# A change to a kernel

A Trainium2 kernel in raw Bass. Each change is traced through the code before it is run; then its result is given, and at the end why.

## The inputs

From the reference program:

~~~python
D_MODEL = 1024
BATCH = 1
SEQ = 1024
DEPTH = 1
CHUNK = 64
Q_BLOCK = 128
HEAD_DIM = 64
SB_WIDTH = 3 * D_MODEL // 8
SB_HEADS = SB_WIDTH // HEAD_DIM
RW_WIDTH = 3 * D_MODEL // 8
RW_HEADS = RW_WIDTH // HEAD_DIM
RW_DECAY_RANK = 32
RW_A_RANK = 32
RW_GATE_RANK = 64
RW_GN_EPS = 64e-5
RW_SPLIT = (RW_WIDTH, RW_WIDTH, RW_WIDTH, RW_DECAY_RANK, RW_A_RANK, RW_GATE_RANK)
RW_IN_WIDTH = sum(RW_SPLIT)
GLA_VAL_WIDTH = D_MODEL // 4
GLA_KEY_WIDTH = GLA_VAL_WIDTH // 2
GLA_DV = 64
GLA_HEADS = GLA_VAL_WIDTH // GLA_DV
GLA_DK = GLA_KEY_WIDTH // GLA_HEADS
GLA_GATE_RANK = 16
GLA_GATE_NORMALIZER = 16.0
GLA_SPLIT = (GLA_KEY_WIDTH, GLA_KEY_WIDTH, GLA_VAL_WIDTH, GLA_GATE_RANK, GLA_VAL_WIDTH)
GLA_IN_WIDTH = sum(GLA_SPLIT)
MIX_WIDTH = SB_WIDTH + RW_WIDTH + GLA_VAL_WIDTH
IN_WIDTH = 3 * SB_WIDTH + RW_IN_WIDTH + GLA_IN_WIDTH
D_FF = 4 * D_MODEL
EPS = 1e-6
kernel_name = 'hybrid_sb_rwkv7_gla_block'
_drawn_inputs = setup_inputs
def setup_inputs(seed: int = 0) -> dict:
    key = jax.random.key(seed)
    ks = jax.random.split(key, 26)
    f32 = jnp.float32
    L = DEPTH
    def nrm(k, shape, scale):
        return jax.random.normal(k, shape, f32) * scale
    def gain(k, shape):
        return 1.0 + 0.05 * jax.random.normal(k, shape, f32)
    return {
        'x': nrm(ks[0], (BATCH, SEQ, D_MODEL), 1.0),
        'pre_mix_g': gain(ks[1], (L, D_MODEL)),
        'w_in': nrm(ks[2], (L, D_MODEL, IN_WIDTH), D_MODEL ** -0.5),
        'sb_norm_g': gain(ks[3], (L, SB_WIDTH)),
        'rw_mu': jax.random.uniform(ks[4], (L, RW_IN_WIDTH), f32, 0.2, 0.8),
        'rw_w0': jax.random.uniform(ks[5], (L, RW_WIDTH), f32, -5.0, 1.0),
        'rw_w_up': nrm(ks[6], (L, RW_DECAY_RANK, RW_WIDTH), 0.5 * RW_DECAY_RANK ** -0.5),
        'rw_a0': nrm(ks[7], (L, RW_WIDTH), 0.1),
        'rw_a_up': nrm(ks[8], (L, RW_A_RANK, RW_WIDTH), 0.5 * RW_A_RANK ** -0.5),
        'rw_g_up': nrm(ks[9], (L, RW_GATE_RANK, RW_WIDTH), RW_GATE_RANK ** -0.5),
        'rw_k_k': 0.85 + 0.05 * jax.random.normal(ks[10], (L, RW_WIDTH), f32),
        'rw_k_a': gain(ks[11], (L, RW_WIDTH)),
        'rw_r_k': nrm(ks[12], (L, RW_WIDTH), 0.1),
        'rw_gn_g': gain(ks[13], (L, RW_WIDTH)),
        'rw_gn_b': nrm(ks[14], (L, RW_WIDTH), 0.01),
        'gla_gate_up': nrm(ks[15], (L, GLA_GATE_RANK, GLA_KEY_WIDTH), GLA_GATE_RANK ** -0.5),
        'gla_gate_b': nrm(ks[16], (L, GLA_KEY_WIDTH), 0.5),
        'gla_norm_g': gain(ks[17], (L, GLA_VAL_WIDTH)),
        'w_out': nrm(ks[18], (L, MIX_WIDTH, D_MODEL), MIX_WIDTH ** -0.5),
        'post_mix_g': gain(ks[19], (L, D_MODEL)),
        'pre_ffn_g': gain(ks[20], (L, D_MODEL)),
        'w_ff1': nrm(ks[21], (L, D_MODEL, D_FF), D_MODEL ** -0.5),
        'w_ff2': nrm(ks[22], (L, D_FF, D_MODEL), D_FF ** -0.5),
        'post_ffn_g': gain(ks[23], (L, D_MODEL)),
    }
def setup_inputs(seed=0):
    import zlib
    import numpy as np
    out = dict(_drawn_inputs(seed))
    spreads = {}
    factors = {'rw_w_up': 5.736,
     'rw_a0': 3.247,
     'rw_k_k': 4.828,
     'rw_k_a': 3.16,
     'rw_gn_g': 3.516,
     'rw_gn_b': 8.0,
     'gla_norm_g': 4.149}
    for name, (base, spread) in spreads.items():
        noise = np.random.default_rng([zlib.crc32(name.encode()), seed]).standard_normal(out[name].shape)
        drawn = base * np.exp(spread * noise) if base else spread * noise
        out[name] = __import__('jax').numpy.asarray(drawn.astype(out[name].dtype))
    for name, factor in factors.items():
        out[name] = (out[name] * factor).astype(out[name].dtype)
    return out
~~~

## The kernel

This version passes the check below. Parts that the changes do not touch are left out, as marked.

~~~python
from contextlib import ExitStack
import concourse.bass as bass
from concourse import mybir
ALU = mybir.AluOpType
ACT = mybir.ActivationFunctionType
AX = mybir.AxisListType
F32 = mybir.dt.float32
F32R = mybir.dt.float32r
U32 = mybir.dt.uint32
P = 128
D = 1024
T = 1024
KB = D // P
TB = T // P
HALF = 512
NH = T // HALF
SBW = 384
RWW = 384
PAIRS = 3
IN_W = 3216
MIX = 1024
# ... lines 22 to 39 left out
class Region:
    def __init__(self, nc, stack, tag):
        self.nc, self.stack, self.tag = nc, stack, tag
        self.semaphores, self.numbers = ExitStack(), []
        stack.callback(self.clear)
    def sb(self, name, shape, dt=F32):
        return self.stack.enter_context(self.nc.sbuf_tensor(f"{self.tag}_{name}", shape, dt))
    def bank(self, name, cols=HALF):
        return self.stack.enter_context(self.nc.psum_tensor(f"{self.tag}_ps_{name}", [P, cols], F32))
    def sem(self, name):
        got = self.semaphores.enter_context(self.nc.semaphore(f"{self.tag}_{name}"))
        self.numbers.append(got.num)
        return got
    def clear(self):
        if self.numbers:
            runs = []
            for n in sorted(self.numbers):
                if runs and runs[-1].stop == n:
                    runs[-1] = range(runs[-1].start, n + 1)
                else:
                    runs.append(range(n, n + 1))
            with self.nc.Block() as block:
                @block.sync
                def _(sp):
                    for run in runs:
                        sp.sem_clear(run)
# ... lines 66 to 71 stand in the diff
        self.xt, self.sq, self.ss = r.sb("xt", [P, TB, D]), r.sb("sq", [P, D]), r.sb("ss", [P, TB])
        self.raw = [r.sb(f"raw{s}", [P, KB, P]) for s in range(2)]
        self.x_in = [r.sem(f"x_in{j}") for j in range(TB)]
        self.w_in = [r.sem(f"w_in{s}") for s in range(2)]
        self.squared = r.sem("squared")
        self.x_d = x.rearrange("b (j p) d -> (b j) p d", p=P)
        self.w_d = w_in.rearrange("l (k p) n -> p (l k) n", p=P)
    def load(self, sp, tiles):
        for j in tiles:
            sp.dma_start(self.xt[:, j, :], self.x_d[j]).then_inc(self.x_in[j], 16)
    def load_weights(self, sp):
        for s in range(2):
            sp.dma_start(self.raw[s][:], self.w_d[:, :, s * P:(s + 1) * P]).then_inc(self.w_in[s], 16)
# ... lines 85 to 91 left out
def constants(nc, con, args, first=None):
    ident, masks = con["ident"], con["masks"]
    m = {name: masks[:, n, :] for n, name in enumerate(MASKS)}
    levels = con["levels"]
    with ExitStack() as st:
# ... lines 97 to 100 left out
        loaded, zeroed, filled = r.sem("loaded"), r.sem("zeroed"), r.sem("filled")
        turned, made, cut = r.sem("turned"), r.sem("made"), r.sem("cut")
        block = st.enter_context(nc.Block())
        @block.sync
        def _(sp):
# ... lines 106 to 108 left out
            for name, n in PARAMS:
                at = COL[name]
                sp.dma_start(rows[at:at + n, :],
                             args[name].rearrange("l (n p) -> (l n) p", p=P)).then_inc(loaded, 16)
# ... lines 113 to 115 left out
        if first:
            @block.scalar
            def _(act):
                first.square(act)
        @block.gpsimd
        def _(pool):
            pool.memset(ident[:], 0.0).then_inc(zeroed, 1)
# ... lines 123 to 126 left out
            pool.memset(m["ones"], 1.0).then_inc(made, 1)
# ... lines 128 to 144 left out
            for n in range(6):
                if n >= 1:
                    pool.wait_ge(cut, 2 * n)
                blocks(same[n % 2][:], 2 << n)
        @block.tensor
        def _(pe):
            pe.wait_ge(loaded, 16 * len(PARAMS))
            pe.wait_ge(filled, 1)
            pe.transpose(colp[:, 0:P], rows[:], ident[:]).then_inc(turned, 1)
        @block.vector
        def _(dve):
            SELECTS = 5 + 6
            for n in range(6):
                dve.wait_ge(made, SELECTS + 2 * (n + 1))
                before = ident[:] if n == 0 else same[(n - 1) % 2][:]
                dve.tensor_tensor(levels[:, n, :], same[n % 2][:], before, ALU.subtract).then_inc(cut, 1)
                dve.wait_ge(cut, 2 * n + 1)
                dve.tensor_tensor(levels[:, n, :], levels[:, n, :], m["above"], ALU.mult).then_inc(cut, 1)
            done = 12
            for name, a, b, op in (("up16", "same16", "above", ALU.mult), ("up64", "same64", "above", ALU.mult),
                                   ("upd64", "same64", "from_diag", ALU.mult),
                                   ("low16", "same16", "below", ALU.mult),
                                   ("low64", "same64", "same32", ALU.subtract),
                                   ("low32", "same32", "same16", ALU.subtract),
                                   ("low64", "low64", "below", ALU.mult),
                                   ("low32", "low32", "below", ALU.mult)):
# ... lines 171 to 176 stand in the diff
    ident, col = con["ident"], con["col"]
    PAIRED = IN_W // (2 * P)
    REST = IN_W - PAIRED * 2 * P
    NARROW = REST - P
    with ExitStack() as st:
        r = Region(nc, st, "prj")
        xt, ss, raw, w_in_s, w_d = first.xt, first.ss, first.raw, first.w_in, first.w_d
        rs = r.sb("rs", [P, TB])
        hH, hL = r.sb("hH", [P, KB, T], F32R), r.sb("hL", [P, KB, T], F32R)
        wH = [r.sb(f"wH{s}", [P, KB, P], F32R) for s in range(2)]
        wL = [r.sb(f"wL{s}", [P, KB, P], F32R) for s in range(2)]
# ... lines 188 to 190 left out
        rooted, scaled = r.sem("rooted"), r.sem("scaled")
        rdone = r.sem("rdone")
        turned, high, low = r.sem("turned"), r.sem("high"), r.sem("low")
        w_high, w_low = [r.sem(f"w_high{s}") for s in range(2)], [r.sem(f"w_low{s}") for s in range(2)]
        multiplied = [r.sem(f"mul{s}") for s in range(2)]
        ev0, ev1 = [r.sem(f"ev0_{s}") for s in range(2)], [r.sem(f"ev1_{s}") for s in range(2)]
        stored = [r.sem(f"stored{s}") for s in range(2)]
        block = st.enter_context(nc.Block())
        @block.sync
        def _(sp):
            for s in range(2):
                sp.sem_inc(stored[s], 16)
            def load(s, i, at, n):
                sp.wait_ge(w_high[s], i + 1)
                sp.wait_ge(w_low[s], i + 1)
                sp.dma_start(raw[s][:, :, 0:n], w_d[:, :, bass.ds(at, n)]).then_inc(w_in_s[s], 16)
            def store(s, i, at, n):
                sp.wait_ge(ev0[s], i + 2)
                sp.wait_ge(ev1[s], i + 2)
                sp.dma_start(proj[bass.ds(at, n), :], stage[s][0:n, :]).then_inc(stored[s], 16)
# ... lines 211 to 224 left out
        def _(act):
# ... lines 226 to 230 left out
            for g in range(KB * NH):
                kb, h = g // NH, g % NH
                act.wait_ge(turned, g + 1)
                act.activation(hH[:, kb, h * HALF:(h + 1) * HALF], tbank[g % 4][:], ACT.Copy,
                               scale=col[:, COL["pre_mix_g"] + kb:COL["pre_mix_g"] + kb + 1]).then_inc(high, 1)
            def block_work(s, i, n):
                act.wait_ge(w_in_s[s], i * 16 + 16)
                act.wait_ge(multiplied[s], i + 1)
                act.copy(wH[s][:, :, 0:n], raw[s][:, :, 0:n]).then_inc(w_high[s], 1)
            def take(s, i, n):
                act.wait_ge(multiplied[s], i + 2)
                act.wait_ge(stored[s], i * 16 + 16)
                act.copy(stage[s][0:n, 0:HALF], bank[s][0][0:n, :]).then_inc(ev0[s], 1)
# ... lines 244 to 255 left out
        def _(dve):
# ... lines 257 to 260 left out
            dve.tensor_scalar(rs[:], ss[:], 1.0 / D, EPS, ALU.mult, ALU.add).then_inc(rdone, 1)
# ... lines 262 to 266 left out
            for g in range(KB * NH):
                kb, h = g // NH, g % NH
                dve.wait_ge(high, g + 1)
                hs = slice(h * HALF, (h + 1) * HALF)
                dve.scalar_tensor_tensor(hL[:, kb, hs], tbank[g % 4][:],
                                         col[:, COL["pre_mix_g"] + kb:COL["pre_mix_g"] + kb + 1],
                                         hH[:, kb, hs].bitcast(F32), ALU.mult, ALU.subtract).then_inc(low, 1)
            def split_low(s, i, n):
                dve.wait_ge(w_high[s], i + 2)
                dve.wait_ge(multiplied[s], i + 1)
                dve.tensor_tensor(wL[s][:, :, 0:n], raw[s][:, :, 0:n], wH[s][:, :, 0:n].bitcast(F32),
                                  ALU.subtract).then_inc(w_low[s], 1)
            def take(s, i, n):
                dve.wait_ge(multiplied[s], i + 2)
                dve.wait_ge(stored[s], i * 16 + 16)
                dve.tensor_copy(stage[s][0:n, HALF:T], bank[s][1][0:n, :]).then_inc(ev1[s], 1)
# ... lines 283 to 294 left out
        def _(pe):
# ... lines 296 to 298 left out
            for g in range(KB * NH):
                kb, h = g // NH, g % NH
                if g >= 4:
                    pe.wait_ge(low, g - 3)
# ... lines 303 to 306 left out
            pe.wait_ge(low, KB * NH)
            def products(s, i, n):
# ... lines 309 to 311 left out
                for h in range(NH):
                    hs = slice(h * HALF, (h + 1) * HALF)
                    for kb in range(KB):
                        for q, (w, a) in enumerate(((wL, hH), (wH, hL), (wH, hH))):
                            m = pe.matmul(bank[s][h][0:n, :] if n == P else bank[s][h][:, :],
                                          w[s][:, kb, 0:P], a[:, kb, hs],
                                          start=(kb == 0 and q == 0), stop=(kb == KB - 1 and q == 2))
                m.then_inc(multiplied[s], 1)
            with pe.Fori(0, PAIRED) as i:
                for s in range(2):
                    products(s, i, P)
            products(0, PAIRED, P)
# ... lines 324 to 336 stand in the diff
        ss = r.sb("ss", [P, TB, 4])
        bank = [r.bank(f"b{i}") for i in range(4)]
        tbank = [r.bank(f"tb{i}") for i in range(4)]
        raw_in = [r.sem(f"raw_in{s}") for s in range(4)]
        gains = r.sem("gains")
        x_in = [r.sem(f"x_in{s}") for s in range(2)]
        high, low = r.sem("high"), r.sem("low")
        multiplied, kept, squared = r.sem("multiplied"), r.sem("kept"), r.sem("squared")
        mean, root, inv = r.sem("mean"), r.sem("root"), r.sem("inv")
        added, squared1 = r.sem("added"), r.sem("squared1")
        mean1, root1, inv1 = r.sem("mean1"), r.sem("root1"), r.sem("inv1")
        normed, turned, hhigh, hlow, stored = (r.sem("normed"), r.sem("turned"), r.sem("hhigh"),
# ... lines 349 to 357 stand in the diff
            width = T if kind == "m" else HALF
            src = raw[n % 4][:, 0:width]
            if kind == "m":
                return src, mH[:, k, :], mL[:, k, :]
            return src, wH[:, k, :], wL[:, k, :]
        @block.sync
        def _(sp):
            for n, (kind, k) in enumerate(pieces):
                if n >= 4:
                    sp.wait_ge(low, n - 3)
                if kind == "m":
                    sp.dma_start(raw[n % 4][:], m_d[k]).then_inc(raw_in[n % 4], 16)
                else:
                    c = int(kind[1]) * HALF
                    sp.dma_start(raw[n % 4][:, 0:HALF], w_d[k][:, c:c + HALF]).then_inc(raw_in[n % 4], 16)
                if n == 3:
                    sp.dma_start(postB[:], broadcast_rows(post_g)).then_inc(gains, 16)
                    sp.dma_start(preB[:], broadcast_rows(pre_g)).then_inc(gains, 16)
            sp.wait_ge(low, len(pieces))
# ... lines 377 to 384 left out
            sp.wait_ge(added, TB)
            sp.dma_start(x1_d[TB - 1], xt[(TB - 1) % 2][:]).then_inc(stored, 16)
            sp.wait_ge(stored, 16 * TB)
        @block.scalar
# ... lines 389 to 395 stand in the diff
            def residual(j):
                ys = y[j % 2]
                act.wait_ge(kept, j + 1)
                if j == 0:
                    act.wait_ge(low, len(pieces))
                if j >= 2:
                    act.wait_ge(turned, 2 * j - 2)
                act.activation(ys[:, 0:HALF], half0[:, j, :], ACT.Square,
                               accum_out=ss[:, j, 0:1]).then_inc(squared, 1)
                act.wait_ge(multiplied, TB + j + 1)
                act.activation(ys[:, HALF:D], bank[j % 4][:], ACT.Square,
# ... lines 407 to 409 left out
            def normed_rows(j):
# ... lines 411 to 414 left out
                for b in range(2):
                    act.wait_ge(turned, 2 * j + b + 1)
                    act.copy(hH[:, 4 * b:4 * b + 4, j * P:(j + 1) * P],
                             tbank[(2 * j + b) % 4][:].rearrange("p (k t) -> p k t", k=4)).then_inc(hhigh, 1)
            for j in range(TB + 1):
                if j < TB:
                    residual(j)
                if j:
# ... lines 423 to 436 stand in the diff
            dve.wait_ge(gains, 32)
            def residual(j):
                ys, xs = y[j % 2], xt[j % 2]
                s0, s1 = ss[:, j, 0:1], ss[:, j, 1:2]
# ... lines 441 to 443 left out
                dve.tensor_scalar(s0, s0, 1.0 / D, EPS, ALU.mult, ALU.add).then_inc(mean, 1)
# ... lines 445 to 447 left out
                dve.scalar_tensor_tensor(ys[:, 0:HALF], half0[:, j, :], s0, postB[:, 0:HALF],
                                         ALU.mult, ALU.mult).then_inc(inv, 1)
                dve.scalar_tensor_tensor(ys[:, HALF:D], bank[j % 4][:], s0, postB[:, HALF:D],
# ... lines 451 to 454 left out
            def normed_rows(j):
                s2 = ss[:, j, 2:3]
                dve.wait_ge(squared1, j + 1)
                dve.tensor_scalar(s2, s2, 1.0 / D, EPS, ALU.mult, ALU.add).then_inc(mean1, 1)
# ... lines 459 to 463 left out
            def take_low(j):
                for b in range(2):
                    dve.wait_ge(hhigh, 2 * j + b + 1)
                    dst = slice(4 * b, 4 * b + 4)
                    dve.tensor_tensor(hL[:, dst, j * P:(j + 1) * P],
                                      tbank[(2 * j + b) % 4][:].rearrange("p (k t) -> p k t", k=4),
                                      hH[:, dst, j * P:(j + 1) * P].bitcast(F32), ALU.subtract).then_inc(hlow, 1)
# ... lines 471 to 477 left out
        def _(pe):
            def product(half, j):
                n = half * TB + j
                b = bank[j % 4]
                if half == 0 and j >= 4:
                    pe.wait_ge(kept, j - 3)
                if half == 1 and j >= 4:
# ... lines 485 to 496 stand in the diff
                for b in range(2):
                    n = 2 * j + b
                    if n >= 4:
                        pe.wait_ge(hlow, n - 3)
                    for k in range(4):
                        kb = 4 * b + k
                        i = pe.transpose(tbank[n % 4][:, k * P:(k + 1) * P],
                                         y[j % 2][:, kb * P:(kb + 1) * P], ident[:])
# ... lines 505 to 513 left out
def feed_forward(nc, con, x1, w1, w2, post_g, hH, hL, out):
    FB = 4
    NE = DFF // (FB * P)
    with ExitStack() as st:
# ... lines 518 to 531 left out
        w1_in = [r.sem(f"w1_in{s}") for s in range(2)]
        w2_in = [r.sem(f"w2_in{s}") for s in range(2)]
        w1_high, w1_low = [r.sem(f"w1_high{s}") for s in range(2)], [r.sem(f"w1_low{s}") for s in range(2)]
        w2_high, w2_low = r.sem("w2_high"), r.sem("w2_low")
        hidden = [r.sem(f"hidden{s}") for s in range(2)]
        rectified, squared, g_high, g_low = r.sem("rectified"), r.sem("squared"), r.sem("g_high"), r.sem("g_low")
        summed, added, cleared, used = r.sem("summed"), r.sem("added"), r.sem("cleared"), r.sem("used")
        gains, x_in = r.sem("gains"), [r.sem(f"x_in{s}") for s in range(2)]
        ysq, mean, root, inv, final = r.sem("ysq"), r.sem("mean"), r.sem("root"), r.sem("inv"), r.sem("final")
        stored = r.sem("stored")
# ... lines 542 to 549 left out
        def _(sp):
            sp.dma_start(postB[:], broadcast_rows(post_g)).then_inc(gains, 16)
# ... lines 552 to 585 left out
        def _(act):
            for s in range(2):
                act.sem_inc(w1_high[s], 1)
            def split1(s, use):
                act.wait_ge(w1_in[s], use * 16 + 16)
                act.wait_ge(hidden[s], use + 1)
                act.copy(w1H[s][:], raw1[s][:]).then_inc(w1_high[s], 1)
            def split2(i, e):
# ... lines 594 to 596 left out
                act.copy(w2H[:, i, :], raw2[i % 2][:]).then_inc(w2_high, 1)
# ... lines 598 to 627 left out
        def _(pool):
            pool.memset(acc[:], 0.0).then_inc(cleared, 1)
        @block.vector
        def _(dve):
# ... lines 632 to 637 left out
            def split1(s, use):
                dve.wait_ge(w1_high[s], use + 2)
                dve.wait_ge(hidden[s], use + 1)
                dve.tensor_tensor(w1L[s][:], raw1[s][:], w1H[s][:].bitcast(F32), ALU.subtract).then_inc(w1_low[s], 1)
            def split2(i, e):
                dve.wait_ge(w2_high, e * FB + i + 1)
                dve.tensor_tensor(w2L[:, i, :], raw2[i % 2][:], w2H[:, i, :].bitcast(F32),
                                  ALU.subtract).then_inc(w2_low, 1)
            for s in range(2):
                split1(s, 0)
            def slice_work(e, last):
                for i in range(FB):
                    for m in W2_AT[i]:
                        split2(m, e)
                    for h in range(NH):
# ... lines 653 to 657 left out
                        dve.tensor_tensor(gL[:, i, hs], g32[:], gH[:, i, hs].bitcast(F32),
                                          ALU.subtract).then_inc(g_low, 1)
# ... lines 660 to 672 left out
            def finish(j):
# ... lines 674 to 677 left out
                dve.tensor_scalar(s0, s0, 1.0 / D, EPS, ALU.mult, ALU.add).then_inc(mean, 1)
# ... lines 679 to 689 left out
        def _(pe):
# ... lines 691 to 730 left out
def rwkv(nc, con, args, proj, mixed):
    ident, col = con["ident"], con["col"]
    mask = {name: con["masks"][:, n, :] for n, name in enumerate(MASKS)}
# ... lines 734 to 739 left out
    with ExitStack() as st:
        r = Region(nc, st, "rw")
        raw = {n: r.sb(f"raw_{n}", [P, T + 1]) for n in "rkv"}
        low_raw, low = r.sb("low_raw", [P, T + 1]), r.sb("low", [P, T])
# ... lines 744 to 772 left out
        def s(name):
            if name not in sems:
                sems[name] = r.sem(name)
# ... lines 776 to 791 left out
        LAST = PAIRS - 1
# ... lines 793 to 795 left out
        def _(sp):
            sp.sem_inc(s("stored"), 16)
            sp.dma_start(low_raw[:, 1:T + 1], proj[RW_LOW:RW_LOW + P, :]).then_inc(low_in, 16)
            def load(k, reused):
                if reused:
                    sp.wait_ge(s("pre_w"), k)
                    sp.wait_ge(s("pre_a"), k)
                for part_, p0, p1 in (("rw_w_up", 0, 32), ("rw_a_up", 32, 64)):
                    sp.dma_start(up[p0:p1, :], args[part_].rearrange("l p n -> (l p) n")[:, bass.ds(k * P, P)]
                                 ).then_inc(s("in_up"), 16)
                for n, at in (("k", RW_K), ("r", RW_R), ("v", RW_V)):
                    if reused:
                        sp.wait_ge(s("shift_" + n), k)
                    sp.dma_start(raw[n][:, 1:T + 1], proj[bass.ds(k * P + at, P), :]).then_inc(s("in_" + n), 16)
            def finish(i):
                sp.wait_ge(s("mixed"), i + 1)
                sp.sem_inc(s("sp_passed"), 1)
                sp.dma_start(mixed[bass.ds(i * P + SBW, P), :], out).then_inc(s("stored"), 16)
# ... lines 814 to 841 left out
            sp.wait_ge(s("stored"), 16 * PAIRS + 16)
        @block.gpsimd
        def _(pool):
# ... lines 845 to 874 left out
        def _(act):
# ... lines 876 to 998 left out
        def _(dve):
# ... lines 1000 to 1181 left out
        def _(pe):
# ... lines 1183 to 1205 left out
            def turn(n, k):
                src, made = {"a": (b[8], "at"), "b": (b[6], "bt"), "k": (b[10], "kt"), "v": (vs_, "shift_v")}[n]
# ... lines 1208 to 1380 left out
def gla(nc, con, args, proj, mixed):
    ident, col, levels = con["ident"], con["col"], con["levels"]
# ... lines 1383 to 1386 left out
    with ExitStack() as st:
# ... lines 1388 to 1410 left out
        def s(name):
            if name not in sems:
                sems[name] = r.sem(name)
# ... lines 1414 to 1418 left out
        def _(sp):
            sp.dma_start(gd[:], proj[GLA_GD:GLA_GD + 16, :]).then_inc(s("in_gd"), 16)
            sp.dma_start(gate_up[:], args["gla_gate_up"].rearrange("l p n -> (l p) n")).then_inc(s("in_gd"), 16)
            for dst, at, n, name in LOADS:
                sp.dma_start(dst[:], proj[at:at + n, :]).then_inc(s("in_" + name), 16)
            for n in range(2):
                sp.wait_ge(s("mixed"), n + 1)
                sp.dma_start(mixed[SBW + RWW + n * P:SBW + RWW + (n + 1) * P, :], result[n][:]).then_inc(s("stored"), 16)
            sp.wait_ge(s("stored"), 32)
        @block.gpsimd
        def _(pool):
            pool.memset(start[:], 1.0).then_inc(s("ones"), 1)
            pool.wait_ge(s("ones"), 1)
# ... lines 1432 to 1443 left out
        def _(act):
# ... lines 1445 to 1492 left out
            for n in range(4):
                act.wait_ge(s("o_mm"), n + 1)
                act.copy(O[:, 2 * n:2 * n + 2, :], banks[n][:].rearrange("p (j v) -> p j v", v=WV)).then_inc(s("o"), 1)
# ... lines 1496 to 1499 left out
            for m in range(2):
                for h in range(NH):
                    act.wait_ge(s("back"), 2 * m + h + 1)
                    act.activation(result[m][:, h * HALF:(h + 1) * HALF], banks[4 + 2 * m + h][:], ACT.Copy,
                                   scale=col[:, COL["gla_norm_g"] + m:COL["gla_norm_g"] + m + 1]).then_inc(s("gained"), 1)
        @block.vector
        def _(dve):
# ... lines 1507 to 1520 left out
            dve.tensor_tensor(c3(kout[:]), c3(cum[:])[:, :, C - 1:C].to_broadcast([P, NC, C]), c3(cum[:]),
                              ALU.subtract).then_inc(s("to_last"), 1)
            def differences(n):
# ... lines 1524 to 1531 left out
                dve.tensor_tensor(d[:, :, 1, :], cu[:, :, 1, :], mid, ALU.subtract).then_inc(s("diff"), 1)
# ... lines 1533 to 1607 left out
            for m in range(2):
                w("gained", 2 * m + 2)
                dve.tensor_tensor(result[m][:], result[m][:], sg[m][:], ALU.mult).then_inc(s("mixed"), 1)
        @block.tensor
        def _(pe):
# ... lines 1613 to 1676 left out
            for m_ in range(2):
                for h in range(2):
                    for jj in range(4):
                        j = 4 * h + jj
# ... lines 1681 to 1689 stand in the diff
    CAP = float(2 ** 60)
    UNITS = []
    for c in range(QC):
        for kb in range(PER * (c + 1) - 1, -1, -1):
# ... lines 1694 to 1696 left out
    NZ, AHEAD = 4, 2
    with ExitStack() as st:
        r = Region(nc, st, "sb")
# ... lines 1700 to 1705 left out
        SP = [r.sb(f"SP{n}", [P, HALF]) for n in range(4)]
        R = [[r.sb(f"R{h}{n}", [P, HALF]) for n in range(2)] for h in range(2)]
        W = [r.sb(f"W{n}", [P, HALF]) for n in range(4)]
        tri, ones = r.sb("tri", [P, P]), r.sb("ones", [P, P])
# ... lines 1710 to 1716 left out
        def s(name):
            if name not in sems:
                sems[name] = r.sem(name)
            return sems[name]
# ... lines 1721 to 1726 stand in the diff
            h, c, kb, off, first = UNITS[u]
            return slice(off, HALF)
        @block.sync
        def _(sp):
            sp.sem_inc(s("stored"), 16)
            def load(i, reused):
                if reused:
                    sp.wait_ge(s("k"), i * 2)
                    sp.wait_ge(s("q"), i * 2)
                    sp.wait_ge(s("v_mm"), i * 2)
                for h in range(2):
                    for half in range(2):
                        rows = slice(DH * half, DH * half + DH)
                        sp.dma_start(kd[h][rows, :], proj[bass.ds(i * P + SB_K + DH * h, DH), :]).then_inc(s("in_k"), 16)
                        sp.dma_start(qd[h][rows, :], proj[bass.ds(i * P + SB_Q + DH * h, DH), :]).then_inc(s("in_q"), 16)
                sp.dma_start(vp[:], proj[bass.ds(i * P + SB_V, P), :]).then_inc(s("in_v"), 16)
            def store(i):
                sp.wait_ge(s("mixed"), i * 2 + 2)
                sp.sem_inc(s("sp_passed"), 1)
                sp.dma_start(mixed[bass.ds(i * P, P), :], outT[:]).then_inc(s("stored"), 16)
            load(0, False)
# ... lines 1748 to 1753 stand in the diff
        def _(pool):
            def units(i, later):
                nth = [0, 0]
                for u in range(NU):
                    h, c, kb, off, first = UNITS[u]
                    new, old = R[h][(nth[h] + 1) % 2], R[h][nth[h] % 2]
                    nth[h] += 1
                    pool.wait_ge(s("sp"), i * NU + u + 1)
                    if u >= 4 or later:
                        pool.wait_ge(s("tri_mm"), i * NU + u - 1)
                    if kb > 0:
                        if first:
                            pool.sem_inc(s("pool_passed"), 1)
                            pool.tensor_copy(new[:, off:], SP[u % 4][:, off:]).then_inc(s("sum"), 1)
                        else:
                            pool.wait_ge(s("sum"), i * NU + u - 1)
                            pool.tensor_tensor(new[:, off:], old[:, off:], SP[u % 4][:, off:], ALU.add
                                               ).then_inc(s("sum"), 1)
                        if off:
                            pool.memset(new[:, off - P:off], 0.0)
                    else:
                        pool.sem_inc(s("sum"), 1)
                    if kb >= PER * c:
                        pool.wait_ge(s("weight"), i * NU + u + 1)
                        pool.sem_inc(s("pool_passed"), 1)
                        w = W[u % 4][:, off:off + P]
                        pool.affine_select(out=w, in_=w, compare_op=ALU.is_gt, fill=0.0, base=0,
                                           pattern=[[1, P]], channel_multiplier=-1)
                    pool.drain().then_inc(s("cut"), 1)
# ... lines 1783 to 1786 left out
        def _(act):
            def split(i, h, later):
                act.wait_ge(s("in_k"), i * 64 + 64)
                act.wait_ge(s("in_q"), i * 64 + 64)
                if later:
                    act.wait_ge(s("z"), i * NU)
                act.copy(kS[h][:], kd[h][:]).then_inc(s("k_high"), 1)
                act.activation(qH[h][:], qd[h][:], ACT.Copy, scale=DH ** -0.5).then_inc(s("q_high"), 1)
# ... lines 1795 to 1808 left out
            def gain(i):
                act.wait_ge(s("gain"), i + 1)
                act.wait_ge(s("stored"), i * 16 + 16)
                for n in range(2):
                    act.wait_ge(s("back"), i * 2 + n + 1)
                    act.activation(outT[:, n * HALF:(n + 1) * HALF], BACK[n][:], ACT.Copy, scale=small_gain[:]
                                   ).then_inc(s("mixed"), 1)
            def units(i, later, last):
                for n in range(2):
                    act.wait_ge(s("v_mm"), i * 2 + n + 1)
                    act.copy(vn[:, 4 * n:4 * n + 4, :], Z[n][:].rearrange("p (j f) -> p j f", f=P)).then_inc(s("v"), 1)
                def exp_of_z(u):
                    act.wait_ge(s("z"), i * NU + u + 1)
                    if u >= 4 or later:
                        act.wait_ge(s("sp"), i * NU + u - 3)
                    act.activation(E[u % 4][:, span(u)], Z[u % NZ][:, span(u)], ACT.Exp).then_inc(s("exp"), 1)
                def log_of_e(u):
                    act.wait_ge(s("capped"), i * NU + u + 1)
                    act.activation(E[u % 4][:, span(u)], E[u % 4][:, span(u)], ACT.Ln, bias=1.0).then_inc(s("log"), 1)
                def weight(u):
                    act.wait_ge(s("tri_mm"), i * NU + u + 1)
                    if u >= 4 or later:
                        act.wait_ge(s("v_mul"), i * NU + u - 3)
                    act.activation(W[u % 4][:, span(u)], Z[u % NZ][:, span(u)], ACT.Exp).then_inc(s("weight"), 1)
                for u in range(-AHEAD, NU):
                    if u + AHEAD < NU:
                        exp_of_z(u + AHEAD)
                    if u >= 0:
                        weight(u)
                    if u + AHEAD < NU:
# ... lines 1839 to 1844 stand in the diff
                        root(i - 1)
                    if later and u == BACK_AT:
                        gain(i - 1)
                take_outputs(i)
            act.preload_act_table_set(EXP_LN)
            for h in range(2):
                split(0, h, False)
            units(0, False, False)
            with act.Fori(1, LAST) as i:
                units(i, True, False)
            units(LAST, True, True)
            square(LAST)
            root(LAST)
            gain(LAST)
        @block.vector
        def _(dve):
            dve.tensor_scalar(tri[:], mask["to_diag"], -1.0, None, ALU.mult)
            dve.tensor_scalar(ones[:], mask["ones"], -1.0, None, ALU.mult).then_inc(s("signs"), 1)
            def split(i):
                for h in range(2):
                    dve.wait_ge(s("k_high"), i * 2 + h + 1)
                    dve.tensor_tensor(kS[h][DH:P, :], kd[h][DH:P, :], kS[h][DH:P, :].bitcast(F32), ALU.subtract
                                      ).then_inc(s("k"), 1)
                    dve.wait_ge(s("q_high"), i * 2 + h + 1)
                    dve.scalar_tensor_tensor(qL[h][:], qd[h][:], DH ** -0.5, qH[h][:].bitcast(F32),
                                             ALU.mult, ALU.subtract).then_inc(s("q"), 1)
            def mean(i):
                dve.tensor_copy(small_gain[:], col[:, bass.ds(i + COL["sb_norm_g"], 1)]).then_inc(s("gain"), 1)
                dve.wait_ge(s("osq"), i + 1)
                dve.tensor_reduce(small[:, 0, :], osq[:].rearrange("p j (h v) -> p (j h) v", v=DH), AX.X, ALU.add
                                  ).then_inc(s("ssum"), 1)
                dve.wait_ge(s("ssum"), i + 1)
                dve.tensor_scalar(small[:, 0, :], small[:, 0, :], 1.0 / DH, EPS, ALU.mult, ALU.add).then_inc(s("mean"), 1)
            def scale(i):
                dve.wait_ge(s("root"), i * 2 + 2)
# ... lines 1880 to 1886 stand in the diff
                                      ).then_inc(s("capped"), 1)
                def softplus(u):
                    h, c, kb, off, first = UNITS[u]
                    dve.wait_ge(s("log"), i * NU + u + 1)
                    if u >= 4 or later:
                        dve.wait_ge(s("tri_mm"), i * NU + u - 3)
                        dve.wait_ge(s("sum"), i * NU + u - 3)
                    diag = kb >= PER * c
                    m = dve.tensor_tensor(SP[u % 4][:, span(u)], Z[u % NZ][:, span(u)], E[u % 4][:, span(u)], ALU.max)
                    if diag:
                        m.then_inc(s("diag"), 1)
                        D = sum(1 for x in UNITS[:u + 1] if x[2] >= PER * x[1])
                        dve.wait_ge(s("diag"), i * ND + D)
                        w = SP[u % 4][:, off:off + P]
                        m = dve.tensor_tensor(w, w, mask["above"], ALU.mult)
                    m.then_inc(s("sp"), 1)
# ... lines 1903 to 1917 stand in the diff
        def _(pe):
            pe.wait_ge(s("signs"), 1)
            def back(i):
                pe.wait_ge(s("normed"), i + 1)
                for n in range(2):
                    for j in range(4):
                        m = pe.transpose(BACK[n][:, j * P:(j + 1) * P], O[:, 4 * n + j, :], ident[:])
                    m.then_inc(s("back"), 1)
            def units(i, later):
                pe.wait_ge(s("in_v"), i * 16 + 16)
                if later:
                    pe.wait_ge(s("weight"), i * NU)
                for n in range(2):
                    for j in range(4):
                        m = pe.transpose(Z[n][:, j * P:(j + 1) * P], vp[:, (4 * n + j) * P:(4 * n + j + 1) * P], ident[:])
# ... lines 1933 to 1944 left out
                nth = [0, 0]
                def sums(u):
# ... lines 1947 to 1952 left out
                    if not first:
                        pe.wait_ge(s("cut"), i * NU + u - 1)
# ... lines 1955 to 1957 left out
                def values(u):
                    h, c, kb, off, first = UNITS[u]
                    pe.wait_ge(s("cut"), i * NU + u + 1)
# ... lines 1961 to 1963 left out
                    if later and (h, c) == (0, 1) and first:
                        pe.wait_ge(s("mixed"), i * 2)
# ... lines 1966 to 1971 left out
                for u in range(-AHEAD, NU + 1):
# ... lines 1973 to 1978 left out
                    if later and u == BACK_AT:
                        back(i - 1)
            units(0, False)
            with pe.Fori(1, PAIRS) as i:
                units(i, True)
            pe.wait_ge(s("o"), PAIRS * 4)
            back(LAST)
def hybrid_block(nc, args, out):
    proj = nc.dram_tensor("projected", [IN_W, T], F32, kind="Internal").ap()
    mixed = nc.dram_tensor("mixed", [MIX, T], F32, kind="Internal").ap()
# ... lines 1989 to 1995 stand in the diff
            with ExitStack() as rows:
                first = Rows(nc, rows, args["x"], args["w_in"])
                constants(nc, con, args, first)
# ... lines 1999 to 2008 stand in the diff
        "w_out", "post_mix_g", "pre_ffn_g", "w_ff1", "w_ff2", "post_ffn_g"]
def kernel(**inputs):
    import numpy as np
    import concourse.bacc as bacc
    from concourse.bass_utils import run_bass_kernel_spmd
    nc = bacc.Bacc("TRN2", target_bir_lowering=False, num_devices=1)
    arrays, args = {}, {}
    for name in _INS:
        a = np.ascontiguousarray(inputs[name])
        arrays[f"in_{name}"] = a
        args[name] = nc.dram_tensor(f"in_{name}", a.shape, mybir.dt.from_np(a.dtype), kind="ExternalInput").ap()
    out = nc.dram_tensor("out_x", [1, T, D], F32, kind="ExternalOutput").ap()
    hybrid_block(nc, args, out)
    r = run_bass_kernel_spmd(nc, [arrays], core_ids=[0])
    return r.results[0]["out_x"]
~~~

## The check

Each version is built for the chip and then run in the instruction-level simulator with its race detector on. The run must end, and the outputs must be finite and agree with the reference within bounds. A version can fail by a data race, a semaphore race, a deadlock, NaN or inf, wrong values, a read of memory that it has not written, or a refusal by the build. The simulator fills memory that was never written with NaN and refuses most reads of bytes that still belong to an earlier tile.

## Change 1, to the kernel above

~~~diff
--- before.py
+++ after.py
@@ -66,6 +66,7 @@
         self.semaphores.close()
 MASKS = ("ones", "above", "from_diag", "below", "to_diag", "same16", "same32", "same64",
          "up16", "up64", "upd64", "low16", "low32", "low64")
+SB_MASKS = ("ones", "to_diag", "above")
 class Rows:
     def __init__(self, nc, stack, x, w_in):
         r = Region(nc, stack, "rows")
@@ -171,6 +172,8 @@
                 dve.wait_ge(cut, done)
                 dve.tensor_tensor(m[name], m[a], m[b], op).then_inc(cut, 1)
                 done += 1
+            for n, name in enumerate(SB_MASKS):
+                dve.tensor_copy(con["sb_masks"][:, n, :], m[name]).then_inc(cut, 1)
             dve.wait_ge(turned, 1)
             dve.tensor_copy(con["col"][:], colp[:, 0:P]).then_inc(cut, 1)
 def projection(nc, con, first, proj):
@@ -324,13 +327,36 @@
             products(1, PAIRED, NARROW)
 def broadcast_rows(ap, n=P):
     return ap.to_broadcast((n, ap.shape[1]))
-def output_projection(nc, con, x, mixed, w_out, post_g, pre_g, x1, hH, hL):
+class Ahead:
+    def __init__(self, nc, stack, mixed, w_out, hH, hL):
+        r = Region(nc, stack, "ahead")
+        self.wH, self.wL = r.sb("wH", [P, KB, HALF], F32R), r.sb("wL", [P, KB, HALF], F32R)
+        self.raw = [r.sb(f"raw{s}", [P, D]) for s in range(2)]
+        self.raw_in = [r.sem(f"raw_in{s}") for s in range(2)]
+        self.high, self.low = r.sem("high"), r.sem("low")
+        self.m_d = mixed.rearrange("(k p) t -> k p t", p=P)
+        self.w_d = w_out.rearrange("l (k p) n -> (l k) p n", p=P)
+        self.pieces = ([(self.m_d[k], T, hH[:, k, :], hL[:, k, :]) for k in range(SBW // P, KB)]
+                       + [(self.w_d[k][:, 0:HALF], HALF, self.wH[:, k, :], self.wL[:, k, :]) for k in range(KB)])
+    def load(self, sp):
+        for n, (src, width, _, _) in enumerate(self.pieces):
+            if n >= 2:
+                sp.wait_ge(self.low, n - 1)
+            sp.dma_start(self.raw[n % 2][:, 0:width], src).then_inc(self.raw_in[n % 2], 16)
+    def split_high(self, act, n):
+        _, width, h, _ = self.pieces[n]
+        act.wait_ge(self.raw_in[n % 2], 16 * (n // 2 + 1))
+        act.copy(h, self.raw[n % 2][:, 0:width]).then_inc(self.high, 1)
+    def split_low(self, dve, n):
+        _, width, h, l = self.pieces[n]
+        dve.wait_ge(self.high, n + 1)
+        dve.tensor_tensor(l, self.raw[n % 2][:, 0:width], h.bitcast(F32), ALU.subtract).then_inc(self.low, 1)
+def output_projection(nc, con, ahead, x, post_g, pre_g, x1, hH, hL):
     ident = con["ident"]
     with ExitStack() as st:
         r = Region(nc, st, "out")
         raw = [r.sb(f"raw{s}", [P, D]) for s in range(4)]
-        mH, mL = r.sb("mH", [P, KB, T], F32R), r.sb("mL", [P, KB, T], F32R)
-        wH, wL = r.sb("wH", [P, KB, D // 2], F32R), r.sb("wL", [P, KB, D // 2], F32R)
+        mH, mL, wH, wL, m_d, w_d = hH, hL, ahead.wH, ahead.wL, ahead.m_d, ahead.w_d
         half0 = r.sb("half0", [P, TB, HALF])
         y, xt = raw[0:2], raw[2:4]
         postB, preB = r.sb("postB", [P, D]), r.sb("preB", [P, D])
@@ -349,9 +375,8 @@
                                                r.sem("hlow"), r.sem("stored"))
         x_d = x.rearrange("b (j p) d -> (b j) p d", p=P)
         x1_d = x1.rearrange("(j p) d -> j p d", p=P)
-        m_d = mixed.rearrange("(k p) t -> k p t", p=P)
-        w_d = w_out.rearrange("l (k p) n -> (l k) p n", p=P)
-        pieces = [("m", k) for k in range(KB)] + [("w0", k) for k in range(KB)] + [("w1", k) for k in range(KB)]
+        NM = SBW // P
+        pieces = [("m", k) for k in range(NM)] + [("w1", k) for k in range(KB)]
         block = st.enter_context(nc.Block())
         def piece(n):
             kind, k = pieces[n]
@@ -389,7 +414,7 @@
         def _(act):
             for n in range(len(pieces)):
                 act.wait_ge(raw_in[n % 4], 16 * (n // 4 + 1))
-                if n == 2 * KB:
+                if n == NM:
                     act.wait_ge(multiplied, TB)
                 src, dst, _ = piece(n)
                 act.copy(dst, src).then_inc(high, 1)
@@ -423,14 +448,14 @@
                     normed_rows(j - 1)
         @block.vector
         def _(dve):
-            for n in range(2 * KB):
+            for n in range(NM):
                 dve.wait_ge(high, n + 1)
                 src, h, l = piece(n)
                 dve.tensor_tensor(l, src, h.bitcast(F32), ALU.subtract).then_inc(low, 1)
             for j in range(TB):
                 dve.wait_ge(multiplied, j + 1)
                 dve.tensor_copy(half0[:, j, :], bank[j % 4][:]).then_inc(kept, 1)
-            for n in range(2 * KB, 3 * KB):
+            for n in range(NM, len(pieces)):
                 dve.wait_ge(high, n + 1)
                 src, h, l = piece(n)
                 dve.tensor_tensor(l, src, h.bitcast(F32), ALU.subtract).then_inc(low, 1)
@@ -485,12 +510,15 @@
                     pe.wait_ge(normed, j - 3)
                 if half == 1 and j == 0:
                     pe.wait_ge(kept, TB)
-                for k in range(KB):
-                    if j == 0:
-                        pe.wait_ge(low, (half + 1) * KB + k + 1)
+                order = list(range(NM, KB)) + list(range(NM)) if half == 0 else list(range(KB))
+                for nth, k in enumerate(order):
+                    if j == 0 and half == 0 and k < NM:
+                        pe.wait_ge(low, k + 1)
+                    if j == 0 and half == 1:
+                        pe.wait_ge(low, NM + k + 1)
                     for q, (m, w) in enumerate(((mL, wH), (mH, wL), (mH, wH))):
                         i = pe.matmul(b[:], m[:, k, j * P:(j + 1) * P], w[:, k, :],
-                                      start=(k == 0 and q == 0), stop=(k == KB - 1 and q == 2))
+                                      start=(nth == 0 and q == 0), stop=(nth == KB - 1 and q == 2))
                 i.then_inc(multiplied, 1)
             def turn(j):
                 pe.wait_ge(normed, j + 1)
@@ -1681,9 +1709,9 @@
                         m = pe.transpose(banks[4 + 2 * m_ + h][:, jj * P:(jj + 1) * P],
                                          O[:, j, m_ * P:(m_ + 1) * P], ident[:])
                     m.then_inc(s("back"), 1)
-def stick_breaking(nc, con, args, proj, mixed):
+def stick_breaking(nc, con, args, proj, mixed, ahead=None):
     ident, col = con["ident"], con["col"]
-    mask = {name: con["masks"][:, n, :] for n, name in enumerate(MASKS)}
+    mask = {name: con["sb_masks"][:, n, :] for n, name in enumerate(SB_MASKS)}
     DH = 64
     QC = T // HALF
     PER = HALF // P
@@ -1721,6 +1749,7 @@
         ND = sum(1 for x in UNITS if x[2] >= PER * x[1])
         LAST = PAIRS - 1
         SQUARE_AT, MEAN_AT, ROOT_AT, SCALE_AT, BACK_AT = 0, 3, 2, 5, 6
+        SPLIT_AT = BACK_AT + 2
         BACK = (OB[0][1], OB[1][1])
         block = st.enter_context(nc.Block())
         def span(u):
@@ -1748,6 +1777,8 @@
             with sp.Fori(0, LAST) as i:
                 load(i + 1, True)
                 store(i)
+            if ahead:
+                ahead.load(sp)
             store(LAST)
             sp.wait_ge(s("stored"), 16 * PAIRS + 16)
         @block.gpsimd
@@ -1839,6 +1870,8 @@
                         log_of_e(u + AHEAD)
                     elif not last:
                         split(i + 1, u + AHEAD - NU, True)
+                    if last and ahead and 0 <= u - SPLIT_AT < len(ahead.pieces):
+                        ahead.split_high(act, u - SPLIT_AT)
                     if later and u == SQUARE_AT:
                         square(i - 1)
                     if later and u == ROOT_AT:
@@ -1880,7 +1913,7 @@
                 o3 = O[:].rearrange("p j (h v) -> p (j h) v", v=DH)
                 dve.tensor_tensor(o3, o3, small[:, 1, :].unsqueeze(2).to_broadcast([P, 2 * TB, DH]), ALU.mult
                                   ).then_inc(s("normed"), 1)
-            def units(i, later):
+            def units(i, later, last=False):
                 def cap(u):
                     dve.wait_ge(s("exp"), i * NU + u + 1)
                     dve.tensor_scalar(E[u % 4][:, span(u)], E[u % 4][:, span(u)], CAP, None, ALU.min
@@ -1903,15 +1936,19 @@
                 for u in range(NU):
                     cap(u)
                     softplus(u)
+                    if last and ahead and 0 <= u - AHEAD - SPLIT_AT < len(ahead.pieces):
+                        ahead.split_low(dve, u - AHEAD - SPLIT_AT)
                     if later and u == MEAN_AT:
                         mean(i - 1)
                     if later and u == SCALE_AT:
                         scale(i - 1)
             split(0)
             units(0, False)
-            with dve.Fori(1, PAIRS) as i:
+            with dve.Fori(1, LAST) as i:
                 split(i)
                 units(i, True)
+            split(LAST)
+            units(LAST, True, last=True)
             mean(LAST)
             scale(LAST)
         @block.tensor
@@ -1989,7 +2026,8 @@
     x1 = nc.dram_tensor("x_after_mixers", [T, D], F32, kind="Internal").ap()
     with ExitStack() as st:
         r = Region(nc, st, "all")
-        con = {"ident": r.sb("ident", [P, P]), "col": r.sb("col", [P, P])}
+        con = {"ident": r.sb("ident", [P, P]), "col": r.sb("col", [P, P]),
+               "sb_masks": r.sb("sb_masks", [P, len(SB_MASKS), P])}
         with ExitStack() as mixers:
             m = Region(nc, mixers, "mix")
             con["masks"], con["levels"] = m.sb("masks", [P, len(MASKS), P]), m.sb("levels", [P, 6, P])
@@ -1999,10 +2037,11 @@
                 projection(nc, con, first, proj)
             rwkv(nc, con, args, proj, mixed)
             gla(nc, con, args, proj, mixed)
-            stick_breaking(nc, con, args, proj, mixed)
         hH, hL = r.sb("hH", [P, KB, T], F32R), r.sb("hL", [P, KB, T], F32R)
-        output_projection(nc, con, args["x"], mixed, args["w_out"], args["post_mix_g"], args["pre_ffn_g"],
-                          x1, hH, hL)
+        with ExitStack() as output:
+            ahead = Ahead(nc, output, mixed, args["w_out"], hH, hL)
+            stick_breaking(nc, con, args, proj, mixed, ahead)
+            output_projection(nc, con, ahead, args["x"], args["post_mix_g"], args["pre_ffn_g"], x1, hH, hL)
         feed_forward(nc, con, x1, args["w_ff1"], args["w_ff2"], args["post_ffn_g"], hH, hL, out)
 _INS = ["x", "pre_mix_g", "w_in", "sb_norm_g", "rw_mu", "rw_w0", "rw_w_up", "rw_a0", "rw_a_up", "rw_g_up",
         "rw_k_k", "rw_k_a", "rw_r_k", "rw_gn_g", "rw_gn_b", "gla_gate_up", "gla_gate_b", "gla_norm_g",
~~~

### Trace

1. Hunks in order.
 - `SB_MASKS`: three names.
 - `constants`: three DVE copies into `con["sb_masks"]`, each incrementing `cut`.
 - `Ahead`: new `wH`, `wL`, two `raw` slots, semaphores `raw_in[2]`, `high`, `low`; 13 pieces (mixed blocks 3..7, w_out left halves 0..7).
 - `output_projection`: `mH, mL` become `hH, hL`; `wH, wL` come from `ahead`; pieces shrink to 3 + 8 = 11; ACT, DVE and PE indices and the start/stop order change.
 - `stick_breaking`: masks from `sb_masks`; SP calls `ahead.load`; ACT and DVE split pieces in the last pair; the DVE loop is peeled.
 - `hybrid_block`: allocation order; `stick_breaking` leaves the mixers scope.

2. Who writes `sb_masks`, and from complete sources? Sources are "ones", "to_diag" and "above", made on Pool. The DVE has passed `dve.wait_ge(made, SELECTS + 2 * (n + 1))` with n = 5, so made ≥ 23, past the 11 that `SELECTS` counts. The mask list in the same program changes only the up/low names. Extra `cut` increments come after every printed wait: Pool needs at most 10, and the DVE's waits precede them. The three names match the printed uses in `stick_breaking` (`to_diag`, `ones`, `above`). Readers run in a later Block.

3. Is the mixed data ready for `ahead`? Blocks 3..7 are rows 384..1023. `rwkv` writes rows 384..767 and SP ends with `sp.wait_ge(s("stored"), 16 * PAIRS + 16)`; `gla` writes 768..1023 and waits 32. The Trainium skill's DMA page makes the full completion count the proof of landing, and both waits are for the full count. `stick_breaking` itself stores rows 0..383, disjoint from the loads in flight.

4. Slot reuse in `Ahead.load`. Piece 0 and 1 load freely. Piece 2 waits low ≥ 1, so split_low(0) is done, and it had waited high ≥ 1: both readers of raw[0] are finished. Piece 7 waits low ≥ 6 (piece 5, the same slot 1). Piece 12 waits low ≥ 11 (piece 10). On one `raw_in` semaphore only one DMA is ever in flight, and the waits 16*(n//2+1) run 16, 16, 32, ..., 112 for n = 12. No mix of increments can satisfy them.

5. Do all 13 pieces get split? `SPLIT_AT` = 8. With 4 + 8 key blocks per head and two heads, NU = 24 (the loop over h is among the left-out lines, but `h` takes 0 and 1). ACT handles u = 8..20; the DVE handles u = 10..22. Both ranges lie inside 0..23.

6. Can the new waits form a cycle? SP reaches `ahead.load` after store(1), which needs mixed ≥ 4. That comes from gain(1), issued by ACT at u = 6 of the last pair, before the first split_high at u = 8. gain(1) needs back(1), PE at u = 6, after the DVE's scale(1) at u = 5. So SP is free in time.
 Middle, n = 5: ACT at u = 13 waits for raw piece 5, hence low ≥ 4, that is split_low(3), on the DVE at u = 13 after cap(13) and softplus(13). Those need exp(13) and log(13), issued by ACT at u = 11. softplus(13) also needs tri_mm and sum through unit 9; Pool's possible wait for weight(9) is met by ACT at u = 9. split_low(3) needs high ≥ 4, issued by ACT at u = 11. Everything is earlier on ACT.
 Conversely the DVE at split_low(5), u = 15, waits high 6 from ACT at u = 13, whose log(15) needs capped(15), which the DVE issues before that split. weight(13) needs sp(13), also earlier.
 Last, n = 12: ACT u = 20 needs low ≥ 11 from the DVE at u = 20, which needs ACT u ≤ 18. Then store(LAST) waits mixed 6 from gain(LAST), which needs stored ≥ 48: 16 plus stores 0 and 1. The chain closes without a loop.

7. Peeled DVE loop: `dve.Fori(1, LAST)` runs i = 1, then `split(LAST)` and `units(LAST, True, last=True)` with i = 2, so the pairs are 0, 1, 2 as before. `mean(LAST)` already took an integer. `ACT` takes the same shape.

8. Does `output_projection` read finished `hH`, `hL`, `wH`, `wL` for blocks 3..7? product(0,0) runs k = 3,4,5,6,7 with no wait, since those writes belong to the previous Block. The last `low` increment has no waiter, so this rests on the Block's end joining the engines. The base relies on that too: the final `con["col"]` copy in `constants` increments `cut` with no later printed wait and is read in later Blocks. Blocks 0..2 are waited for with low ≥ k+1. start falls on nth = 0 (k = 3), stop on nth = 7 (k = 2): one clear and eight accumulated blocks per bank.

9. Piece counters: n = 0..2 are m blocks, 3..10 are w1. ACT at n == 3 waits `multiplied` ≥ 8 before overwriting `wH`, so all half-0 products are past; the DVE writes `wL` only after high ≥ 4. PE in half 1 waits low ≥ 4..11, matching the eight w1 pieces. SP pieces 4, 5, 6 wait low 1, 2, 3; piece 7 waits low 4, after half 0; gains still go out at n = 3. `kept` reaches 8 from copies that need only half 0, so there is no cycle.

10. Is the aliasing of `mH` with the output `hH` a hazard? normed_rows(j) writes hH columns j*P..(j+1)*P, all eight blocks, and product(1,j) reads exactly those columns. ACT order is residual(j+1) then normed_rows(j); residual(j+1) waits `multiplied` ≥ TB + j + 2. For j = 0 that is 10, products (1,0) and (1,1) complete. For j = 7, ACT had waited 16 in residual(7). Half 0 is long finished. take_low writes hL after `hhigh`, itself after that wait. Other columns still being multiplied are not touched.

11. Space. Resident during `stick_breaking`: hH and hL 65,536; ahead weights 32,768 and raw 8,192; sb_masks 1,536; ident and col 1,024: 109,056 bytes per partition. SP, R and W take 24,576 and tri/ones 1,024; E and the q/k/v/O buffers are among the left-out declarations. If q and k copies are [P, T], the whole comes near 200 KiB against the roughly 208 KiB usable; the exact total cannot be formed. The old masks and levels (10,240) are released, which offsets part of the growth. In `output_projection`, 32 KiB of weights moved and 64 KiB of m buffers vanished. PSUM is unchanged.

12. Operands: ACT copies F32 SBUF to F32R, the DVE subtracts SBUF operands starting at partition 0; the scalar engine's Copy is a filler function in every table set, so the preloaded exp/ln set stays valid. The new semaphores are cleared by their Region when `output` closes, after both Blocks.

13. Weighing: no race, count error or cycle survives. The riskiest new access is the overwrite of `hH` while half 1 still multiplies, closed by `act.wait_ge(multiplied, TB + j + 1)` ahead of the previous block's copy. Residual doubt is SBUF space in `stick_breaking`, which the printed lines cannot settle. The forecast is a pass.

Verdict before the run: it passes the check (chance of passing: 83 in 100).

### Result

The version passed the check.

## Why change 1 passed

A near version deadlocked:

~~~text
DeadlockException: Deadlock detected!
simulate(): machine quiescent with 8 timeline(s) still parked — deadlock:
  Core 0: SP waits for ACT, ACT waits for SP.
  The program has branches, so an instruction said to be still to come may never run.
  Core 0: SP is stuck at I-4764 (EventSemaphore, just before kernel.py:1775): sb_mixed (Sem224) is 2 and must be >= 4. ACT I-5738 (Activation, kernel.py:1845) would add 1, but comes 8 instructions after I-5724, where ACT is stuck; 3 more instructions would add to it.
[cut]
~~~

From that version to this one:

~~~diff
--- before.py
+++ after.py
@@ -1750,5 +1750,5 @@
         LAST = PAIRS - 1
         SQUARE_AT, MEAN_AT, ROOT_AT, SCALE_AT, BACK_AT = 0, 3, 2, 5, 6
-        SPLIT_AT = 5
+        SPLIT_AT = BACK_AT + 2
         BACK = (OB[0][1], OB[1][1])
         block = st.enter_context(nc.Block())
~~~

The change could most easily have broken on the order between SP and ACT in the last pair. `ahead.load(sp)` comes after the loop whose last trip is `store(1)`, and that begins with `sp.wait_ge(s("mixed"), i * 2 + 2)`, which is 4 for i = 1. The increments 3 and 4 come only from `gain(1)`, which ACT issues at `if later and u == BACK_AT`, u = 6. So ACT must not wait for a piece before then. `SPLIT_AT = BACK_AT + 2` puts the first `split_high` at u = 8.

With `SPLIT_AT = 5`, ACT reaches `split_high(0)` at u = 5 and waits for `raw_in[0]`, a load that SP has not issued. The message fits: `sb_mixed` is 2 and must be >= 4, and I-5738, the activation that would add to it, lies behind I-5724, where ACT is stuck. That I-5724 is this `raw_in` wait is likely; its line is cut. I-5738 and the 3 further instructions match two gains of two activations each.

By the printed order, a value of 6 would also block, since the split stands before `gain` in the trip (not run). The rule comes from the code: each engine's waits run in program order. The later pieces stay free of a cycle because piece n needs only `low` n - 1.

On a chip. No chip run of this version is shown, and a pass in the simulator leaves that open.

The trace in hindsight. The forecast was right. Step 6 decided it: it names `store(1)`, mixed 4, `gain(1)` at u = 6 and the first split at u = 8, the very order that the near version reverses. Step 8 is incomplete: the largest `low` wait in `Ahead` is 11 of 13 increments, so the last two have no printed waiter, and the join at the Block's end serves both. Steps 2 and 5 lean partly on left-out lines (the Pool mask selects, the head loop), and step 11 on buffer shapes whose declarations are left out. The result settles the space doubt of step 11 and, in the simulator, the Block join of step 8.

To carry over. When prefetch loads are queued on an engine behind a store, find which trip of the consumer's engine produces what that store waits for, and check that the consumer's first wait on the prefetch comes after it in program order, statement order within the trip included.
